# A change to a kernel

A Trainium2 kernel in Tile for eight cores. Each change is traced through the code before it is run; then its result is given, and at the end why.

## The inputs

From the reference program:

~~~python
D_MODEL = 1024
BATCH = 1
SEQ = 512
DEPTH = 2
N_EVEN = (DEPTH + 1) // 2
N_ODD = DEPTH // 2
D_FF = 2816
GRID_W = 64
Q_BLOCK = 128
ROPE_THETA = 10000.0
EPS = 1e-6
MLA_HEADS = 8
MLA_Q_RANK = 256
MLA_KV_RANK = 128
MLA_NOPE = 64
MLA_ROPE = 32
MLA_V = 64
DIFF_HEADS = 8
DIFF_HEAD = 32
AB_SIZES = (MLA_Q_RANK, MLA_KV_RANK, MLA_ROPE,
            DIFF_HEADS * 2 * DIFF_HEAD, DIFF_HEADS * 2 * DIFF_HEAD, DIFF_HEADS * 2 * DIFF_HEAD)
AB_SPLITS = [int(v) for v in np.cumsum(AB_SIZES)[:-1]]
AB_IN = int(sum(AB_SIZES))
AB_CAT = MLA_HEADS * MLA_V + DIFF_HEADS * 2 * DIFF_HEAD
C_HEADS = 16
C_KV_HEADS = 4
C_GROUPS = C_HEADS // C_KV_HEADS
C_HEAD = 64
C_SIZES = (C_HEADS * C_HEAD, C_KV_HEADS * C_HEAD, C_KV_HEADS * C_HEAD)
C_SPLITS = [int(v) for v in np.cumsum(C_SIZES)[:-1]]
C_IN = int(sum(C_SIZES))
kernel_name = "hybrid_mla_diff_axialgqa_macaron"
~~~

The reference program's inputs, by name, type and shape, before any split over the cores:

~~~text
x: bfloat16 [1, 512, 1024]
ffn1_norm: bfloat16 [2, 1024]
ffn1_w_gate: bfloat16 [2, 1024, 2816]
ffn1_w_up: bfloat16 [2, 1024, 2816]
ffn1_w_down: bfloat16 [2, 2816, 1024]
mix_norm: bfloat16 [2, 1024]
ffn2_norm: bfloat16 [2, 1024]
ffn2_w_gate: bfloat16 [2, 1024, 2816]
ffn2_w_up: bfloat16 [2, 1024, 2816]
ffn2_w_down: bfloat16 [2, 2816, 1024]
ab_w_in: bfloat16 [1, 1024, 1952]
mla_q_lora_norm: bfloat16 [1, 256]
mla_w_uq: bfloat16 [1, 256, 768]
mla_kv_lora_norm: bfloat16 [1, 128]
mla_w_ukv: bfloat16 [1, 128, 1024]
mla_q_norm: bfloat16 [1, 96]
mla_k_norm: bfloat16 [1, 96]
diff_q_norm: bfloat16 [1, 32]
diff_k_norm: bfloat16 [1, 32]
diff_lambda_q1: bfloat16 [1, 32]
diff_lambda_k1: bfloat16 [1, 32]
diff_lambda_q2: bfloat16 [1, 32]
diff_lambda_k2: bfloat16 [1, 32]
diff_subln: bfloat16 [1, 64]
ab_w_out: bfloat16 [1, 1024, 1024]
c_w_in: bfloat16 [1, 1024, 1536]
c_q_norm: bfloat16 [1, 64]
c_k_norm: bfloat16 [1, 64]
c_w_out: bfloat16 [1, 1024, 1024]
~~~

## The kernel

This version passes the check below. Parts that the changes do not touch are left out, as marked.

~~~python
import math
import numpy as np
import ml_dtypes
from concourse import mybir, bass
from concourse.kernels.custom_comms.mesh import tile_mesh_einops_device as mesh
BF = mybir.dt.bfloat16
HF = mybir.dt.float16
F32 = mybir.dt.float32
I32 = mybir.dt.int32
ACT = mybir.ActivationFunctionType
ALU = mybir.AluOpType
AX = mybir.AxisListType
GROUPS = [list(range(8))]
EPS = 1e-6
D, FF = 1024, 2816
FS = FF // 8
FCH = [(0, 128), (128, 128), (256, 96)]
NB, TB, TO = 2, 256, 32
MAGIC = 1597463007.0
def input_shard_spec():
    c8 = ("core_a", "core_b", "hbm")
    return {
# ... lines 23 to 50 left out
class Tl:
    def __init__(self, slots, make, name=''):
        self.name = name
        self.slots, self.make, self.t, self.users = slots, make, None, []
    def alloc(self):
        if self.t is None:
            self.t = self.make()
    def __getitem__(self, k):
        self.alloc()
        return self.t[k]
class Slots:
    def __init__(self, n):
        self.n, self.order = n, []
class Op:
    __slots__ = ("eng", "dur", "fn", "preds", "succs", "prio", "end", "left", "tiles", "idx", "lat", "rank")
class Program:
    def __init__(self):
        self.ops, self.last_w, self.readers = [], {}, {}
    def rec(self, eng, dur, fn, r=(), w=(), lat=0.16, rank=None, hold=()):
        op = Op()
        op.eng, op.dur, op.fn, op.lat, op.rank = eng, dur, fn, lat, rank
        op.preds, op.succs, op.idx = set(), [], len(self.ops)
        op.tiles = []
        def norm(k):
            return k if isinstance(k, tuple) else (k, None)
        for k in r:
            k = norm(k)
            self._touch(op, k[0])
            for kk, o in self.last_w.get(k[0], {}).items():
                if kk is None or k[1] is None or kk == k[1]:
                    op.preds.update(o)
            self.readers.setdefault(k[0], {}).setdefault(k[1], []).append(op)
        for k in w:
            k = norm(k)
            self._touch(op, k[0])
            lw = self.last_w.setdefault(k[0], {})
            for kk, o in lw.items():
                if kk is None or k[1] is None or kk == k[1]:
                    op.preds.update(o)
            rd = self.readers.setdefault(k[0], {})
            for kk, o in rd.items():
                if kk is None or k[1] is None or kk == k[1]:
                    op.preds.update(p for p in o if p is not op)
                    rd[kk] = []
            if k[1] is None:
                self.last_w[k[0]] = {None: [op]}
            else:
                lw[k[1]] = [op]
        op.preds.discard(op)
        for k in hold:
            self._touch(op, k)
        self.ops.append(op)
        return op
# ... lines 104 to 109 left out
    def schedule(self):
        ops = self.ops
# ... lines 112 to 118 left out
        free, avail, order = {}, {}, []
# ... lines 120 to 136 left out
        while n < len(ops):
            best = None
            for e, l in avail.items():
                c = [(x, o) for o in l for x in (est(o),) if x is not None]
                if not c:
                    continue
                t0 = min(x for x, _ in c)
                if best is None or t0 < best[0]:
                    best = (t0, c)
            if best is None:
                print([(e, [(o.idx, [k for k, t in NAMES.items() if t in o.tiles and t not in t.slots.order] if False else [(x.name, [u.idx for u in x.slots.order[len(x.slots.order) - x.slots.n].users if u.end is None]) for x in o.tiles if x not in x.slots.order and len(x.slots.order) >= x.slots.n]) for o in l]) for e, l in avail.items()])
            assert best is not None, "schedule stuck"
            t0, c = best
            x, o = min(((x, o) for x, o in c if x <= t0 + 0.03),
                       key=lambda q: (q[1].rank if q[1].rank is not None else 0, -q[1].prio, q[1].idx))
            o.end = x + o.dur
            free[o.eng] = o.end
            avail[o.eng].remove(o)
            for tl in o.tiles:
                if tl not in tl.slots.order:
                    tl.slots.order.append(tl)
            for q in o.succs:
                q.left -= 1
# ... lines 160 to 165 left out
def kernel(tc, ins, outs):
    nc = tc.nc
    out = outs[0]
    P = Program()
    rec = P.rec
# ... lines 171 to 174 left out
    ):
        pid = nc.sync.partition_id()
        slot_tab = {}
        def T(pool, shape, dt, name, bufs=None, tag=None):
            tag = tag or name
            if bufs is None:
                return Tl(None, lambda: pool.tile(shape, dt, name=name))
            if tag not in slot_tab:
                slot_tab[tag] = Slots(bufs)
            assert slot_tab[tag].n == bufs
            return Tl(slot_tab[tag], lambda: pool.tile(shape, dt, name=name, tag=tag, bufs=bufs), name)
        def const(shape, dt, name):
            return T(wp, shape, dt, name)
        def bank(shape, dt, name):
            return T(pp, shape, dt, name, 5, "bank")
        chain, nload = [], [0]
        def load(tl, sub, dst, src, us, paced=True):
            def fn():
                ld = nc.sync.dma_start(out=dst(), in_=src())
                if paced:
                    if len(chain) >= 2:
                        tc.add_manual_dep(
                            ld.ins, chain[-2],
                            mybir.DependencyInfo(mybir.DependencyClass.Sync, mybir.DependencyReason.SCHED_ONLY),
                            reason="pace")
                    chain.append(ld.ins.name)
            nload[0] += 1
            rec("SP", us, fn, w=[(tl, sub)], lat=2.0 if paced else 1.6, rank=nload[0])
        xtok = const([64, D], BF, "xtok")
        load(xtok, None, lambda: xtok[:], lambda: ins["x"][0], 0.6, False)
        ident_d = nc.inline_tensor(np.eye(128, dtype=np.float32).astype(ml_dtypes.bfloat16), name="ident_c")
        idh_d = nc.inline_tensor(np.eye(128, dtype=np.float16), name="identh_c")
        tab_d = nc.inline_tensor(_tables(), name="rope_c")
        ident = const([128, 128], BF, "ident")
        load(ident, None, lambda: ident[:], lambda: ident_d[:, :], 0.4, False)
        grow = const([51, 128], BF, "grow")
        for i, nm in enumerate(("ffn1_norm", "mix_norm", "ffn2_norm")):
            load(grow, i, lambda i=i: grow[16 * i:16 * i + 16, :],
                 lambda nm=nm: ins[nm].rearrange("l (c p) -> (l c) p", p=128), 0.4, False)
        load(grow, 3, lambda: grow[48:50, :], lambda: ins["mla_q_lora_norm"][0].rearrange("(c p) -> c p", p=128), 0.4, False)
        load(grow, 4, lambda: grow[50:51, :], lambda: ins["mla_kv_lora_norm"][:, :], 0.4, False)
        W = {}
        def load_ffn(nm, l, paced=True):
            g = const([128, 8, FS], BF, f"wg_{nm}_{l}")
            u = const([128, 8, FS], BF, f"wu_{nm}_{l}")
            d = const([128, 3, D], BF, f"wd_{nm}_{l}")
            gs = ins[f"{nm}_w_gate"][l].rearrange("(c p) f -> p c f", p=128)
            us = ins[f"{nm}_w_up"][l].rearrange("(c p) f -> p c f", p=128)
            for h in range(2):
                load(g, h, lambda h=h: g[:, 4 * h:4 * h + 4], lambda h=h: gs[:, 4 * h:4 * h + 4], 1.1, paced)
                load(u, h, lambda h=h: u[:, 4 * h:4 * h + 4], lambda h=h: us[:, 4 * h:4 * h + 4], 1.1, paced)
            ds = ins[f"{nm}_w_down"][l]
            load(d, 0, lambda: d[:, 0:2], lambda: ds[0:256].rearrange("(k p) n -> p k n", p=128), 1.5, paced)
            load(d, 1, lambda: d[0:96, 2], lambda: ds[256:352], 0.6, paced)
            W[nm, l] = (g, u, d)
        load_ffn("ffn1", 0, False)
        idh = const([128, 128], HF, "idh")
        load(idh, None, lambda: idh[:], lambda: idh_d[:, :], 0.4, False)
        tab = const([128, 6, 4, 32], F32, "tab")
        load(tab, None, lambda: tab[:], lambda: tab_d[:, :, :, :], 1.2)
        gb = const([128, 320], BF, "gb")
        for i, (nm, lo, hi, o) in enumerate((
            ("diff_q_norm", 0, 32, 0), ("diff_q_norm", 0, 32, 32), ("diff_k_norm", 0, 32, 64), ("diff_k_norm", 0, 32, 96),
            ("mla_k_norm", 64, 96, 128), ("mla_k_norm", 0, 64, 160), ("mla_q_norm", 64, 96, 224), ("mla_q_norm", 0, 64, 256),
        )):
            load(gb, i, lambda o=o, n=hi - lo: gb[:, o:o + n],
                 lambda nm=nm, lo=lo, hi=hi: ins[nm][0, lo:hi].partition_broadcast(128), 0.4, False)
        subl = const([128, 64], BF, "subl")
        load(subl, None, lambda: subl[:], lambda: ins["diff_subln"][0].partition_broadcast(128), 0.4, False)
        lamv = const([128, 4, 32], BF, "lamv")
        for i, nm in enumerate(("diff_lambda_q1", "diff_lambda_k1", "diff_lambda_q2", "diff_lambda_k2")):
            load(lamv, i, lambda i=i: lamv[:, i], lambda nm=nm: ins[nm][0].partition_broadcast(128), 0.4, False)
        wab = const([128, 8, 224], BF, "wab")
        wlat = const([128, 8, 384], BF, "wlat")
        ab = ins["ab_w_in"][0].rearrange("(c p) n -> p c n", p=128)
        load(wlat, None, lambda: wlat[:], lambda: ab[:, :, 0:384], 2.4)
        load(wab, 0, lambda: wab[:, :, 0:64], lambda: ab[:, :, bass.ds(1440 + pid * 64, 64)], 0.8)
        load(wab, 1, lambda: wab[:, :, 64:128], lambda: ab[:, :, bass.ds(416 + pid * 64, 64)], 0.8)
        load(wab, 2, lambda: wab[:, :, 128:192], lambda: ab[:, :, bass.ds(928 + pid * 64, 64)], 0.8)
        load(wab, 3, lambda: wab[:, :, 192:224], lambda: ab[:, :, 384:416], 0.7)
        wuq = const([128, 2, 96], BF, "wuq")
        uq = ins["mla_w_uq"][0].rearrange("(c p) n -> p c n", p=128)
        load(wuq, 0, lambda: wuq[:, :, 0:32], lambda: uq[:, :, 64:96], 0.4)
        load(wuq, 1, lambda: wuq[:, :, 32:96], lambda: uq[:, :, 0:64], 0.4)
        wukv = const([128, 128], BF, "wukv")
        load(wukv, None, lambda: wukv[:], lambda: ins["mla_w_ukv"][0], 0.4)
        wabo = const([128, D], BF, "wabo")
        load(wabo, 0, lambda: wabo[0:64], lambda: ins["ab_w_out"][0, bass.ds(pid * 64, 64), :], 0.5)
        load(wabo, 1, lambda: wabo[64:128], lambda: ins["ab_w_out"][0, bass.ds(512 + pid * 64, 64), :], 0.5)
        load_ffn("ffn2", 0)
        load_ffn("ffn1", 1)
        gc = const([128, 192], BF, "gc")
        for i, (o, nm) in enumerate(((0, "c_q_norm"), (64, "c_q_norm"), (128, "c_k_norm"))):
            load(gc, i, lambda o=o: gc[:, o:o + 64], lambda nm=nm: ins[nm][0].partition_broadcast(128), 0.4)
        wc = const([128, 8, 256], BF, "wc")
        cw = ins["c_w_in"][0].rearrange("(c p) n -> p c n", p=128)
        load(wc, 0, lambda: wc[:, :, 0:64], lambda: cw[:, :, bass.ds(1280 + (pid // 2) * 64, 64)], 0.8)
        load(wc, 1, lambda: wc[:, :, 64:192], lambda: cw[:, :, bass.ds(pid * 128, 128)], 0.8)
        load(wc, 2, lambda: wc[:, :, 192:256], lambda: cw[:, :, bass.ds(1024 + (pid // 2) * 64, 64)], 0.8)
        wco = const([128, D], BF, "wco")
        load(wco, None, lambda: wco[:], lambda: ins["c_w_out"][0], 0.8)
        load_ffn("ffn2", 1)
        def pe(cols, fn, r, w, hold=()):
            rec("PE", cols / 1950.0, fn, r, w, lat=0.2, hold=hold)
        def act(n, fn, r, w, ps=True):
            rec("ACT", (0.055 if ps else 0.1) + n / 1200.0, fn, r, w, lat=0.16)
        def dve(n, fn, r, w, ps=True):
            rec("DVE", (0.07 if ps else 0.065) + n / 960.0, fn, r, w, lat=0.16)
        V = nc.vector
        warm = const([128, 1], F32, "warm")
# ... lines 285 to 288 left out
        def st_tile(shape, dt, name):
            return T(pp, shape, dt, name, 1, "st")
# ... lines 291 to 293 left out
        dve(51, lambda: V.tensor_copy(gall[:], gps[:]), [gps], [gall])
        def gain(nm, l):
            i = ("ffn1_norm", "mix_norm", "ffn2_norm").index(nm)
            return lambda: gall[:, 16 * i + 8 * l:16 * i + 8 * l + 8]
# ... lines 298 to 307 left out
        X = [const([128, 8, TO], F32, f"X{b}") for b in range(NB)]
# ... lines 309 to 314 left out
        act(256, lambda: nc.scalar.copy(X[1][:], xps[:, :, TO:2 * TO]), [xps], [X[1]])
        def norm_own(b, g):
            x = X[b]
            sq = T(ap, [128, 8, TO], HF, "sq", 2)
            act(256, lambda: nc.scalar.activation(sq[:], x[:], ACT.Square, scale=1.0 / 32), [x], [sq], False)
            st = st_tile([128, TO], F32, "stn")
            def stat():
                for c in range(8):
                    nc.tensor.matmul(st[:], ones[:], sq[:, c, :], start=c == 0, stop=c == 7)
            pe(400, stat, [ones, sq], [st])
            xg = T(ap, [128, 8, TO], F32, "xg", 2)
            dve(256, lambda: V.tensor_tensor(xg[:], x[:], g().unsqueeze(2).to_broadcast([128, 8, TO]), op=ALU.mult), [x, gall], [xg], False)
            ms = T(ap, [128, TO], F32, "ms", 2)
            dve(TO, lambda: V.tensor_scalar(ms[:], st[:], EPS, None, op0=ALU.add), [st], [ms])
            y = rsqrt(ms, [128, TO], "n")
            xn = T(ap, [128, 8, TO], HF, "xn", 3)
            dve(256, lambda: V.tensor_tensor(xn[:], xg[:], y[:].unsqueeze(1).to_broadcast([128, 8, TO]), op=ALU.mult), [xg, y], [xn], False)
            return xn
        def gather(xn, name="ev", nch=8, bufs=3):
            ev = T(ap, [128, nch, 8, TO], HF, name, bufs)
            rec("Pool", 0.9 + 1.46 * nch / 8,
                lambda: mesh(tc, ev[:], xn[:], repeat="R p c t -> S p c R t", replica_groups=GROUPS), [xn], [ev], lat=0.2)
            return ev, (lambda: ev[:].rearrange("p c r t -> p c (r t)"))
        def reduce_add(b, part, scale):
            f = T(ap, [128, 8, TO], HF, "f", 2)
            rec("Pool", 0.9 + 2.92,
                lambda: mesh(tc, f[:], part[:], reduce="R p S c t -> S p c t", op=ALU.add, replica_groups=GROUPS), [part], [f], lat=0.2)
            dve(256, lambda: V.scalar_tensor_tensor(X[b][:], f[:], scale, X[b][:], op0=ALU.mult, op1=ALU.add), [f, X[b]], [X[b]], False)
        def evac_part(part, ps, j):
            def views():
                return (part[:, :, 2 * j:2 * j + 2, :].rearrange("p s c t -> p c s t"),
                        ps[:].rearrange("p c (s t) -> p c s t", t=TO))
            if j % 2 == 0:
                act(512, lambda: nc.scalar.copy(*views()), [ps], [(part, j)])
            else:
                dve(512, lambda: V.tensor_copy(*views()), [ps], [(part, j)])
        def ffn(nm, l, xin):
            xt, xT = xin
            wg, wu, wd = W[nm, l]
            aT = T(ap, [128, 3, TB], HF, "aT", 2)
            for k, (f0, fn) in enumerate(FCH):
                gp, up = bank([128, TB], F32, "gp"), bank([128, TB], F32, "up")
                def mm(ps, w, f0=f0, fn=fn):
                    for c in range(8):
                        nc.tensor.matmul(ps[0:fn, :], w[:, c, f0:f0 + fn], xT()[:, c, :], start=c == 0, stop=c == 7)
                pe(2048, lambda gp=gp, mm=mm: mm(gp, wg), [wg, xt], [gp], [up])
                pe(2048, lambda up=up, mm=mm: mm(up, wu), [wu, xt], [up])
                th = T(ap, [128, TB], F32, "th", 6)
                act(TB, lambda th=th, gp=gp, fn=fn: nc.scalar.activation(th[0:fn], gp[0:fn], ACT.Tanh, scale=0.5), [gp], [th])
                dve(TB, lambda th=th, gp=gp, fn=fn: V.scalar_tensor_tensor(
                    th[0:fn], th[0:fn], 1.0, gp[0:fn], op0=ALU.add, op1=ALU.mult), [th, gp], [th])
                dve(TB, lambda th=th, up=up, fn=fn, k=k: V.scalar_tensor_tensor(
                    aT[0:fn, k, :], th[0:fn], 1.0 / 16, up[0:fn], op0=ALU.mult, op1=ALU.mult), [th, up], [(aT, k)])
            part = T(ap, [128, 8, 8, TO], HF, "part", 3)
            for j in range(4):
                ps = bank([128, 2, TB], F32, "yps")
                def mm(j=j, ps=ps):
                    for h in range(2):
                        c = 2 * j + h
                        for k, (f0, fn) in enumerate(FCH):
                            nc.tensor.matmul(ps[:, h, :], wd[0:fn, k, c * 128:(c + 1) * 128], aT[0:fn, k, :],
                                             start=k == 0, stop=k == 2)
                pe(6 * TB, mm, [wd, aT], [ps])
                evac_part(part, ps, j)
            return part
        def project_out(oT, w):
            part = T(ap, [128, 8, 8, TO], HF, "part", 3)
            for j in range(4):
                ps = bank([128, 2, TB], F32, "yps")
                def mm(j=j, ps=ps):
                    for h in range(2):
                        c = 2 * j + h
                        nc.tensor.matmul(ps[:, h, :], w[:, c * 128:(c + 1) * 128], oT[:], start=True, stop=True)
                pe(2 * TB, mm, [w, oT], [ps])
                evac_part(part, ps, j)
            return part
# ... lines 391 to 412 left out
        def build_tables(name, gain_t, nseg, kinds):
            n = nseg * 32
            GC, GS = const([128, 4, n], F32, name + "C"), const([128, 4, n], F32, name + "S")
            for i, (a, b, sc, kind) in enumerate(kinds):
                k = b - a
                for q in range(4):
                    def views(q=q, a=a, b=b):
                        return (gain_t[:, a * 32:b * 32].rearrange("p (s j) -> p s j", j=32),
                                GC[:, q, a * 32:b * 32].rearrange("p (s j) -> p s j", j=32),
                                GS[:, q, a * 32:b * 32].rearrange("p (s j) -> p s j", j=32))
                    if kind is None:
                        def f(views=views, sc=sc):
                            g, oc, os_ = views()
                            V.tensor_scalar(oc, g, sc, None, op0=ALU.mult)
                        dve(k * 32, f, [gain_t], [(GC, (i, q))], False)
                        dve(k * 32, lambda views=views: V.memset(views()[2], 0.0), [], [(GS, (i, q))], False)
                        continue
                    def fc(views=views, sc=sc, q=q, k=k, kind=kind):
                        g, oc, os_ = views()
                        V.scalar_tensor_tensor(oc, g, sc, tab[:, 2 * kind, q, :].unsqueeze(1).to_broadcast([128, k, 32]),
                                               op0=ALU.mult, op1=ALU.mult)
                    dve(k * 32, fc, [gain_t, tab], [(GC, (i, q))], False)
                    for h in range(2):
                        def fs(views=views, sc=sc, q=q, k=k, kind=kind, h=h):
                            g, oc, os_ = views()
                            s = tab[:, 2 * kind + 1, q, 16 * h:16 * h + 16].unsqueeze(1).to_broadcast([128, k, 16])
                            V.scalar_tensor_tensor(os_[:, :, 16 * h:16 * h + 16], g[:, :, 16 - 16 * h:32 - 16 * h], sc, s,
                                                   op0=ALU.mult, op1=ALU.mult)
                        dve(k * 16, fs, [gain_t, tab], [(GS, (i, q, h))], False)
            return GC, GS
        def rope_norm(zs, zb, nseg, q0, groups, weps, GC, GS, outs_):
# ... lines 444 to 475 left out
            for a in range(2):
                for (cost, fn, w) in outs_(a):
                    dve(cost, lambda a=a, fn=fn: fn(t1s[a], y), [t1s[a], y], [w], False)
        ev = [gather(norm_own(b, gain("ffn1_norm", 0))) for b in range(NB)]
        def ffn_stage(nm, l, ev, next_gain, next_fn=None):
            nxt = []
            for b in range(NB):
                part = ffn(nm, l, ev[b])
                reduce_add(b, part, 4.0)
                if next_gain is not None:
                    xn = norm_own(b, next_gain)
                    e = gather(xn)
                    nxt.append((e, next_fn(b, xn)) if next_fn else e)
            return nxt
        lat_w = 1.0 / 16
        def latents(b, xn):
            lp = bank([128, 3, TO], F32, "lp")
            def mm():
                for m in range(3):
                    for c in range(8):
                        nc.tensor.matmul(lp[:, m, :], wlat[:, c, m * 128:(m + 1) * 128], xn[:, c, :], start=c == 0, stop=c == 7)
# ... lines 497 to 510 left out
            y = rsqrt(ms, [128, 2, TO], "l")
            ln = T(ap, [128, 3, TO], HF, "ln", 2)
            dve(64, lambda: V.tensor_tensor(ln[:, 0:2], lg[:, 0:2], y[:, 0:1].to_broadcast([128, 2, TO]), op=ALU.mult), [lg, y], [(ln, 0)], False)
            dve(32, lambda: V.tensor_tensor(ln[:, 2:3], lg[:, 2:3], y[:, 1:2], op=ALU.mult), [lg, y], [(ln, 1)], False)
            return gather(ln, "lev", 3, 2)
        evl = ffn_stage("ffn1", 0, ev, gain("mix_norm", 0), latents)
        sm = (1.0 / 96) ** 0.5
        r32, r96 = 32 ** 0.5, 96 ** 0.5
        GC, GS = build_tables("ab", gb, 10, [
            (0, 2, r32 * 32 ** -0.5, 0), (2, 4, r32, 0), (4, 5, r96, 0), (5, 7, r96, None), (7, 8, r96 * sm, 0), (8, 10, r96 * sm, None)])
        weps = const([128, 6], F32, "weps")
        dve(4, lambda: V.memset(weps[:, 0:4], 32 * EPS), [], [(weps, 0)], False)
# ... lines 523 to 529 left out
        dve(1, lambda: V.scalar_tensor_tensor(nlam[:], lame[:, 1:2], -lam_init, lame[:, 0:1], op0=ALU.add, op1=ALU.subtract), [lame], [nlam], False)
        dve(64, lambda: V.tensor_scalar(sublf[:], subl[:], 1.0 - lam_init, None, op0=ALU.mult), [subl], [sublf], False)
        V0 = const([128, 4, 128], HF, "V0")
        qm, km = const([96, 512], HF, "qm"), const([96, 512], HF, "km")
        dqT, dkT = const([64, 512], HF, "dqT"), const([64, 512], HF, "dkT")
        for b in range(NB):
            (xt, xT), (lt, lT) = evl[b]
            zs = []
            for a in range(2):
                z = bank([128, 448], F32, "z")
                tk = slice(a * 128, (a + 1) * 128)
                def mm1(z=z, tk=tk, xT=xT):
                    for c in range(8):
                        nc.tensor.matmul(z[:, 0:224], xT()[:, c, tk], wab[:, c, :], start=c == 0, stop=c == 7)
                def mm2(z=z, tk=tk, lT=lT):
                    nc.tensor.matmul(z[:, 224:288], lT()[:, 2, tk], wukv[:, 0:64], start=True, stop=True)
                    for c in range(2):
                        nc.tensor.matmul(z[:, 288:384], lT()[:, c, tk], wuq[:, c, :], start=c == 0, stop=c == 1)
                    nc.tensor.matmul(z[:, 384:448], lT()[:, 2, tk], wukv[:, 64:128], start=True, stop=True)
                pe(8 * 224, mm1, [xt, wab], [z])
                pe(420, mm2, [lt, wuq, wukv], [z])
                act(128, lambda z=z, q=2 * b + a: nc.scalar.copy(V0[:, q, 0:64], z[:, 384:448]), [z], [(V0, (b, a, 0))])
                act(128, lambda z=z, q=2 * b + a: nc.scalar.copy(V0[:, q, 64:128], z[:, 0:64]), [z], [(V0, (b, a, 1))])
                zs.append(z)
            qk = T(ap, [128, 2, 320], HF, "qk", 2)
            def outs_(a, qk=qk):
                def g1(t1, y):
                    V.tensor_tensor(qk[:, a, 0:128].rearrange("p (g j) -> p g j", j=32), t1[:, 0:128].rearrange("p (g j) -> p g j", j=32),
                                    y[:, a, 0:4].unsqueeze(2).to_broadcast([128, 4, 32]), op=ALU.mult)
                def g2(t1, y):
                    V.tensor_tensor(qk[:, a, 128:320].rearrange("p (g j) -> p g j", j=96), t1[:, 128:320].rearrange("p (g j) -> p g j", j=96),
                                    y[:, a, 4:6].unsqueeze(2).to_broadcast([128, 2, 96]), op=ALU.mult)
                return [(128, g1, (qk, (a, 0))), (192, g2, (qk, (a, 1)))]
            rope_norm(zs, 64, 10, 2 * b, [(0, 4, 1), (4, 2, 3)], weps, GC, GS, outs_)
            for a in range(2):
                q = 2 * b + a
                tp = bank([128, 4, 128], HF, "tp")
                def tr(tp=tp, qk=qk, a=a):
# ... lines 568 to 570 left out
                    nc.tensor.transpose(tp[0:96, 3, :], qk[:, a, 224:320], idh[:])
                pe(512, tr, [(qk, (a, 0)), (qk, (a, 1)), idh], [tp])
                cs = slice(q * 128, (q + 1) * 128)
                dve(128, lambda tp=tp, cs=cs: V.tensor_copy(dqT[:, cs], tp[0:64, 0, :]), [tp], [(dqT, q)])
                act(128, lambda tp=tp, cs=cs: nc.scalar.copy(dkT[:, cs], tp[0:64, 1, :]), [tp], [(dkT, q)])
                dve(128, lambda tp=tp, cs=cs: V.tensor_copy(km[:, cs], tp[0:96, 2, :]), [tp], [(km, q)])
                act(128, lambda tp=tp, cs=cs: nc.scalar.copy(qm[:, cs], tp[0:96, 3, :]), [tp], [(qm, q)])
        ev = []
        for b in range(NB):
            oT = T(ap, [128, TB], HF, "oT", 2)
            for a in range(2):
                q = 2 * b + a
                cs = slice(q * 128, (q + 1) * 128)
                ot = T(ap, [128, 128], HF, "ot", 4)
                rc = T(ap, [128, 3], F32, "rc", 4)
                o, rs = softmax_pv((qm, q), km, lambda cs=cs: qm[:, cs], lambda: km[:], V0, 0)
# ... lines 587 to 601 left out
                dve(64, lambda ot=ot, d=d, y=y: V.scalar_tensor_tensor(ot[:, 64:128], d[:], y[:], sublf[:], op0=ALU.mult, op1=ALU.mult),
                    [d, y, sublf], [(ot, 1)], False)
                tp = bank([128, 128], HF, "otp")
                pe(128, lambda tp=tp, ot=ot: nc.tensor.transpose(tp[:], ot[:], idh[:]), [ot, idh], [tp])
                act(128, lambda oT=oT, tp=tp, a=a: nc.scalar.copy(oT[:, a * 128:(a + 1) * 128], tp[:]), [tp], [(oT, a)])
            part = project_out(oT, wabo)
            reduce_add(b, part, 1.0)
            ev.append(gather(norm_own(b, gain("ffn2_norm", 0))))
        ev = ffn_stage("ffn2", 0, ev, gain("ffn1_norm", 1))
        ev = ffn_stage("ffn1", 1, ev, gain("mix_norm", 1))
        GC2, GS2 = build_tables("c", gc, 6, [
            (0, 1, 1.0, 1), (1, 2, 1.0, 2), (2, 3, 1.0, 1), (3, 4, 1.0, 2), (4, 5, 8.0, 1), (5, 6, 8.0, 2)])
        weps2 = const([128, 3], F32, "weps2")
        dve(3, lambda: V.memset(weps2[:], 64 * EPS), [], [weps2], False)
        V1 = const([128, 4, 64], HF, "V1")
        cqT, ckT = const([128, 512], HF, "cqT"), const([128, 512], HF, "ckT")
        for b in range(NB):
            xt, xT = ev[b]
            zs = []
            for a in range(2):
                z = bank([128, 256], F32, "zc")
                tk = slice(a * 128, (a + 1) * 128)
                def mm(z=z, tk=tk, xT=xT):
                    for c in range(8):
                        nc.tensor.matmul(z[:], xT()[:, c, tk], wc[:, c, :], start=c == 0, stop=c == 7)
                pe(2048, mm, [xt, wc], [z])
                act(64, lambda z=z, q=2 * b + a: nc.scalar.copy(V1[:, q, :], z[:, 0:64]), [z], [(V1, (b, a))])
                zs.append(z)
            qk = T(ap, [128, 2, 320], HF, "qk", 2)
            def outs_(a, qk=qk):
                def g1(t1, y):
                    V.tensor_tensor(qk[:, a, 0:128].rearrange("p (g j) -> p g j", j=64), t1[:, 0:128].rearrange("p (g j) -> p g j", j=64),
                                    y[:, a, 0:2].unsqueeze(2).to_broadcast([128, 2, 64]), op=ALU.mult)
                def g2(t1, y):
                    V.tensor_scalar(qk[:, a, 128:256].rearrange("p (g j) -> p g j", j=64),
                                    t1[:, 128:192].unsqueeze(1).to_broadcast([128, 2, 64]), y[:, a, 2:3], None, op0=ALU.mult)
                return [(128, g1, (qk, (a, 0))), (128, g2, (qk, (a, 1)))]
            rope_norm(zs, 64, 6, 2 * b, [(0, 3, 2)], weps2, GC2, GS2, outs_)
            for a in range(2):
# ... lines 641 to 643 left out
                def tr(tp=tp, qk=qk, a=a):
                    nc.tensor.transpose(tp[:, 0, :], qk[:, a, 0:128], idh[:])
                    nc.tensor.transpose(tp[:, 1, :], qk[:, a, 128:256], idh[:])
                pe(256, tr, [(qk, (a, 0)), (qk, (a, 1)), idh], [tp])
                dve(128, lambda tp=tp, cs=cs: V.tensor_copy(cqT[:, cs], tp[:, 0, :]), [tp], [(cqT, q)])
                act(128, lambda tp=tp, cs=cs: nc.scalar.copy(ckT[:, cs], tp[:, 1, :]), [tp], [(ckT, q)])
        ev = []
        for b in range(NB):
            oT = T(ap, [128, TB], HF, "oT", 2)
            for a in range(2):
                q = 2 * b + a
                cs = slice(q * 128, (q + 1) * 128)
                ot = T(ap, [128, 128], HF, "ot", 4)
                rc = T(ap, [128, 3], F32, "rc", 4)
                for h in range(2):
# ... lines 659 to 661 left out
                    act(64, lambda ot=ot, o=o, rc=rc, h=h, hp=hp: nc.scalar.activation(ot[:, hp], o[:], ACT.Copy, scale=rc[:, h:h + 1]),
                        [o, (rc, h)], [(ot, h)])
                tp = bank([128, 128], HF, "otp")
                pe(128, lambda tp=tp, ot=ot: nc.tensor.transpose(tp[:], ot[:], idh[:]), [ot, idh], [tp])
                act(128, lambda oT=oT, tp=tp, a=a: nc.scalar.copy(oT[:, a * 128:(a + 1) * 128], tp[:]), [tp], [(oT, a)])
            part = project_out(oT, wco)
            reduce_add(b, part, 1.0)
            ev.append(gather(norm_own(b, gain("ffn2_norm", 1))))
        ffn_stage("ffn2", 1, ev, None)
        for b in range(NB):
            xb = T(ap, [128, 8, TO], BF, "xb", 2)
            dve(256, lambda b=b, xb=xb: V.tensor_copy(xb[:], X[b][:]), [X[b]], [xb], False)
            tp = bank([128, 2, 128], BF, "outp")
            def tr(tp=tp, xb=xb):
                for c in range(8):
                    h = c // 2
                    nc.tensor.transpose(tp[32 * h:32 * h + 32, c % 2, :], xb[:, c, :], ident[:], tile_position=(0, 32 * h))
            pe(1024, tr, [xb, ident], [tp])
            fin = T(ap, [128, 256], BF, "fin", 2)
# ... lines 681 to 688 left out
        order = P.schedule()
        E_ = mybir.EngineType
# ... lines 691 to 696 left out
~~~

## The check

Each version is built for the chip and then run in the instruction-level simulator with its race detector on. The run must end, and the outputs must be finite and agree with the reference within bounds. A version can fail by a data race, a semaphore race, a deadlock, NaN or inf, wrong values, a read of memory that it has not written, or a refusal by the build. The simulator fills memory that was never written with NaN and refuses most reads of bytes that still belong to an earlier tile. Tile gives a tile its slot at its first write; tiles of one tag take their slots in the order in which the code first writes them, while other ready work may be reordered; a deadlock over slots is found when the kernel is built.

## Change 1, to the kernel above

~~~diff
--- before.py
+++ after.py
@@ -66,10 +66,11 @@
 class Program:
     def __init__(self):
         self.ops, self.last_w, self.readers = [], {}, {}
-    def rec(self, eng, dur, fn, r=(), w=(), lat=0.16, rank=None, hold=()):
+        self.phase = 0
+    def rec(self, eng, dur, fn, r=(), w=(), lat=0.16, rank=None, hold=(), after=()):
         op = Op()
-        op.eng, op.dur, op.fn, op.lat, op.rank = eng, dur, fn, lat, rank
-        op.preds, op.succs, op.idx = set(), [], len(self.ops)
+        op.eng, op.dur, op.fn, op.lat, op.rank = eng, dur, fn, lat, self.phase if rank is None else rank
+        op.preds, op.succs, op.idx = set(after), [], len(self.ops)
         op.tiles = []
         def norm(k):
             return k if isinstance(k, tuple) else (k, None)
@@ -143,12 +144,10 @@
                 t0 = min(x for x, _ in c)
                 if best is None or t0 < best[0]:
                     best = (t0, c)
-            if best is None:
-                print([(e, [(o.idx, [k for k, t in NAMES.items() if t in o.tiles and t not in t.slots.order] if False else [(x.name, [u.idx for u in x.slots.order[len(x.slots.order) - x.slots.n].users if u.end is None]) for x in o.tiles if x not in x.slots.order and len(x.slots.order) >= x.slots.n]) for o in l]) for e, l in avail.items()])
             assert best is not None, "schedule stuck"
             t0, c = best
             x, o = min(((x, o) for x, o in c if x <= t0 + 0.03),
-                       key=lambda q: (q[1].rank if q[1].rank is not None else 0, -q[1].prio, q[1].idx))
+                       key=lambda q: (q[1].rank, -q[1].prio, q[1].idx))
             o.end = x + o.dur
             free[o.eng] = o.end
             avail[o.eng].remove(o)
@@ -187,95 +186,56 @@
             return T(wp, shape, dt, name)
         def bank(shape, dt, name):
             return T(pp, shape, dt, name, 5, "bank")
-        chain, nload = [], [0]
-        def load(tl, sub, dst, src, us, paced=True):
+        marks, mark_ops, nload, wait = {}, {}, [0], [None]
+        def load(tl, sub, dst, src, us):
+            key, wait[0] = wait[0], None
             def fn():
                 ld = nc.sync.dma_start(out=dst(), in_=src())
-                if paced:
-                    if len(chain) >= 2:
-                        tc.add_manual_dep(
-                            ld.ins, chain[-2],
-                            mybir.DependencyInfo(mybir.DependencyClass.Sync, mybir.DependencyReason.SCHED_ONLY),
-                            reason="pace")
-                    chain.append(ld.ins.name)
+                if key is not None:
+                    tc.add_manual_dep(
+                        ld.ins, marks[key],
+                        mybir.DependencyInfo(mybir.DependencyClass.Sync, mybir.DependencyReason.SCHED_ONLY),
+                        reason="load")
             nload[0] += 1
-            rec("SP", us, fn, w=[(tl, sub)], lat=2.0 if paced else 1.6, rank=nload[0])
+            rec("SP", us, fn, w=[(tl, sub)], lat=1.6, rank=nload[0], after=() if key is None else (mark_ops[key],))
+        def loads_after(key):
+            wait[0] = key
         xtok = const([64, D], BF, "xtok")
-        load(xtok, None, lambda: xtok[:], lambda: ins["x"][0], 0.6, False)
+        load(xtok, None, lambda: xtok[:], lambda: ins["x"][0], 0.6)
         ident_d = nc.inline_tensor(np.eye(128, dtype=np.float32).astype(ml_dtypes.bfloat16), name="ident_c")
         idh_d = nc.inline_tensor(np.eye(128, dtype=np.float16), name="identh_c")
         tab_d = nc.inline_tensor(_tables(), name="rope_c")
         ident = const([128, 128], BF, "ident")
-        load(ident, None, lambda: ident[:], lambda: ident_d[:, :], 0.4, False)
+        load(ident, None, lambda: ident[:], lambda: ident_d[:, :], 0.4)
         grow = const([51, 128], BF, "grow")
         for i, nm in enumerate(("ffn1_norm", "mix_norm", "ffn2_norm")):
             load(grow, i, lambda i=i: grow[16 * i:16 * i + 16, :],
-                 lambda nm=nm: ins[nm].rearrange("l (c p) -> (l c) p", p=128), 0.4, False)
-        load(grow, 3, lambda: grow[48:50, :], lambda: ins["mla_q_lora_norm"][0].rearrange("(c p) -> c p", p=128), 0.4, False)
-        load(grow, 4, lambda: grow[50:51, :], lambda: ins["mla_kv_lora_norm"][:, :], 0.4, False)
+                 lambda nm=nm: ins[nm].rearrange("l (c p) -> (l c) p", p=128), 0.4)
+        load(grow, 3, lambda: grow[48:50, :], lambda: ins["mla_q_lora_norm"][0].rearrange("(c p) -> c p", p=128), 0.4)
+        load(grow, 4, lambda: grow[50:51, :], lambda: ins["mla_kv_lora_norm"][:, :], 0.4)
         W = {}
-        def load_ffn(nm, l, paced=True):
+        def load_ffn(nm, l):
             g = const([128, 8, FS], BF, f"wg_{nm}_{l}")
             u = const([128, 8, FS], BF, f"wu_{nm}_{l}")
             d = const([128, 3, D], BF, f"wd_{nm}_{l}")
             gs = ins[f"{nm}_w_gate"][l].rearrange("(c p) f -> p c f", p=128)
             us = ins[f"{nm}_w_up"][l].rearrange("(c p) f -> p c f", p=128)
             for h in range(2):
-                load(g, h, lambda h=h: g[:, 4 * h:4 * h + 4], lambda h=h: gs[:, 4 * h:4 * h + 4], 1.1, paced)
-                load(u, h, lambda h=h: u[:, 4 * h:4 * h + 4], lambda h=h: us[:, 4 * h:4 * h + 4], 1.1, paced)
+                load(g, h, lambda h=h: g[:, 4 * h:4 * h + 4], lambda h=h: gs[:, 4 * h:4 * h + 4], 1.1)
+                load(u, h, lambda h=h: u[:, 4 * h:4 * h + 4], lambda h=h: us[:, 4 * h:4 * h + 4], 1.1)
+            W[nm, l] = (g, u, d)
+        def load_down(nm, l):
+            d = W[nm, l][2]
             ds = ins[f"{nm}_w_down"][l]
-            load(d, 0, lambda: d[:, 0:2], lambda: ds[0:256].rearrange("(k p) n -> p k n", p=128), 1.5, paced)
-            load(d, 1, lambda: d[0:96, 2], lambda: ds[256:352], 0.6, paced)
-            W[nm, l] = (g, u, d)
-        load_ffn("ffn1", 0, False)
-        idh = const([128, 128], HF, "idh")
-        load(idh, None, lambda: idh[:], lambda: idh_d[:, :], 0.4, False)
-        tab = const([128, 6, 4, 32], F32, "tab")
-        load(tab, None, lambda: tab[:], lambda: tab_d[:, :, :, :], 1.2)
-        gb = const([128, 320], BF, "gb")
-        for i, (nm, lo, hi, o) in enumerate((
-            ("diff_q_norm", 0, 32, 0), ("diff_q_norm", 0, 32, 32), ("diff_k_norm", 0, 32, 64), ("diff_k_norm", 0, 32, 96),
-            ("mla_k_norm", 64, 96, 128), ("mla_k_norm", 0, 64, 160), ("mla_q_norm", 64, 96, 224), ("mla_q_norm", 0, 64, 256),
-        )):
-            load(gb, i, lambda o=o, n=hi - lo: gb[:, o:o + n],
-                 lambda nm=nm, lo=lo, hi=hi: ins[nm][0, lo:hi].partition_broadcast(128), 0.4, False)
-        subl = const([128, 64], BF, "subl")
-        load(subl, None, lambda: subl[:], lambda: ins["diff_subln"][0].partition_broadcast(128), 0.4, False)
-        lamv = const([128, 4, 32], BF, "lamv")
-        for i, nm in enumerate(("diff_lambda_q1", "diff_lambda_k1", "diff_lambda_q2", "diff_lambda_k2")):
-            load(lamv, i, lambda i=i: lamv[:, i], lambda nm=nm: ins[nm][0].partition_broadcast(128), 0.4, False)
-        wab = const([128, 8, 224], BF, "wab")
-        wlat = const([128, 8, 384], BF, "wlat")
-        ab = ins["ab_w_in"][0].rearrange("(c p) n -> p c n", p=128)
-        load(wlat, None, lambda: wlat[:], lambda: ab[:, :, 0:384], 2.4)
-        load(wab, 0, lambda: wab[:, :, 0:64], lambda: ab[:, :, bass.ds(1440 + pid * 64, 64)], 0.8)
-        load(wab, 1, lambda: wab[:, :, 64:128], lambda: ab[:, :, bass.ds(416 + pid * 64, 64)], 0.8)
-        load(wab, 2, lambda: wab[:, :, 128:192], lambda: ab[:, :, bass.ds(928 + pid * 64, 64)], 0.8)
-        load(wab, 3, lambda: wab[:, :, 192:224], lambda: ab[:, :, 384:416], 0.7)
-        wuq = const([128, 2, 96], BF, "wuq")
-        uq = ins["mla_w_uq"][0].rearrange("(c p) n -> p c n", p=128)
-        load(wuq, 0, lambda: wuq[:, :, 0:32], lambda: uq[:, :, 64:96], 0.4)
-        load(wuq, 1, lambda: wuq[:, :, 32:96], lambda: uq[:, :, 0:64], 0.4)
-        wukv = const([128, 128], BF, "wukv")
-        load(wukv, None, lambda: wukv[:], lambda: ins["mla_w_ukv"][0], 0.4)
-        wabo = const([128, D], BF, "wabo")
-        load(wabo, 0, lambda: wabo[0:64], lambda: ins["ab_w_out"][0, bass.ds(pid * 64, 64), :], 0.5)
-        load(wabo, 1, lambda: wabo[64:128], lambda: ins["ab_w_out"][0, bass.ds(512 + pid * 64, 64), :], 0.5)
-        load_ffn("ffn2", 0)
-        load_ffn("ffn1", 1)
-        gc = const([128, 192], BF, "gc")
-        for i, (o, nm) in enumerate(((0, "c_q_norm"), (64, "c_q_norm"), (128, "c_k_norm"))):
-            load(gc, i, lambda o=o: gc[:, o:o + 64], lambda nm=nm: ins[nm][0].partition_broadcast(128), 0.4)
-        wc = const([128, 8, 256], BF, "wc")
-        cw = ins["c_w_in"][0].rearrange("(c p) n -> p c n", p=128)
-        load(wc, 0, lambda: wc[:, :, 0:64], lambda: cw[:, :, bass.ds(1280 + (pid // 2) * 64, 64)], 0.8)
-        load(wc, 1, lambda: wc[:, :, 64:192], lambda: cw[:, :, bass.ds(pid * 128, 128)], 0.8)
-        load(wc, 2, lambda: wc[:, :, 192:256], lambda: cw[:, :, bass.ds(1024 + (pid // 2) * 64, 64)], 0.8)
-        wco = const([128, D], BF, "wco")
-        load(wco, None, lambda: wco[:], lambda: ins["c_w_out"][0], 0.8)
-        load_ffn("ffn2", 1)
-        def pe(cols, fn, r, w, hold=()):
-            rec("PE", cols / 1950.0, fn, r, w, lat=0.2, hold=hold)
+            load(d, 0, lambda: d[:, 0:2], lambda: ds[0:256].rearrange("(k p) n -> p k n", p=128), 1.5)
+            load(d, 1, lambda: d[0:96, 2], lambda: ds[256:352], 0.6)
+        load_ffn("ffn1", 0)
+        def pe(cols, fn, r, w, hold=(), key=None):
+            def marked():
+                marks[key] = fn().ins.name
+            op = rec("PE", cols / 1950.0, fn if key is None else marked, r, w, lat=0.2, hold=hold)
+            if key is not None:
+                mark_ops[key] = op
         def act(n, fn, r, w, ps=True):
             rec("ACT", (0.055 if ps else 0.1) + n / 1200.0, fn, r, w, lat=0.16)
         def dve(n, fn, r, w, ps=True):
@@ -348,7 +308,7 @@
                 act(512, lambda: nc.scalar.copy(*views()), [ps], [(part, j)])
             else:
                 dve(512, lambda: V.tensor_copy(*views()), [ps], [(part, j)])
-        def ffn(nm, l, xin):
+        def ffn(nm, l, xin, key=None):
             xt, xT = xin
             wg, wu, wd = W[nm, l]
             aT = T(ap, [128, 3, TB], HF, "aT", 2)
@@ -356,8 +316,9 @@
                 gp, up = bank([128, TB], F32, "gp"), bank([128, TB], F32, "up")
                 def mm(ps, w, f0=f0, fn=fn):
                     for c in range(8):
-                        nc.tensor.matmul(ps[0:fn, :], w[:, c, f0:f0 + fn], xT()[:, c, :], start=c == 0, stop=c == 7)
-                pe(2048, lambda gp=gp, mm=mm: mm(gp, wg), [wg, xt], [gp], [up])
+                        i = nc.tensor.matmul(ps[0:fn, :], w[:, c, f0:f0 + fn], xT()[:, c, :], start=c == 0, stop=c == 7)
+                    return i
+                pe(2048, lambda gp=gp, mm=mm: mm(gp, wg), [wg, xt], [gp], [up], key=key if k == 0 else None)
                 pe(2048, lambda up=up, mm=mm: mm(up, wu), [wu, xt], [up])
                 th = T(ap, [128, TB], F32, "th", 6)
                 act(TB, lambda th=th, gp=gp, fn=fn: nc.scalar.activation(th[0:fn], gp[0:fn], ACT.Tanh, scale=0.5), [gp], [th])
@@ -476,11 +437,17 @@
             for a in range(2):
                 for (cost, fn, w) in outs_(a):
                     dve(cost, lambda a=a, fn=fn: fn(t1s[a], y), [t1s[a], y], [w], False)
-        ev = [gather(norm_own(b, gain("ffn1_norm", 0))) for b in range(NB)]
-        def ffn_stage(nm, l, ev, next_gain, next_fn=None):
+        ev = []
+        for b in range(NB):
+            P.phase = b
+            ev.append(gather(norm_own(b, gain("ffn1_norm", 0))))
+        def ffn_stage(nm, l, ev, next_gain, next_fn=None, phase=0, after=None):
             nxt = []
             for b in range(NB):
-                part = ffn(nm, l, ev[b])
+                P.phase = phase + b
+                part = ffn(nm, l, ev[b], key=(nm, l, b))
+                if b == 0 and after is not None:
+                    after()
                 reduce_add(b, part, 4.0)
                 if next_gain is not None:
                     xn = norm_own(b, next_gain)
@@ -513,9 +480,43 @@
             dve(64, lambda: V.tensor_tensor(ln[:, 0:2], lg[:, 0:2], y[:, 0:1].to_broadcast([128, 2, TO]), op=ALU.mult), [lg, y], [(ln, 0)], False)
             dve(32, lambda: V.tensor_tensor(ln[:, 2:3], lg[:, 2:3], y[:, 1:2], op=ALU.mult), [lg, y], [(ln, 1)], False)
             return gather(ln, "lev", 3, 2)
-        evl = ffn_stage("ffn1", 0, ev, gain("mix_norm", 0), latents)
+        idh = const([128, 128], HF, "idh")
+        tab = const([128, 6, 4, 32], F32, "tab")
+        gb = const([128, 320], BF, "gb")
+        subl = const([128, 64], BF, "subl")
+        lamv = const([128, 4, 32], BF, "lamv")
+        wab = const([128, 8, 224], BF, "wab")
+        wlat = const([128, 8, 384], BF, "wlat")
+        wuq = const([128, 2, 96], BF, "wuq")
+        wukv = const([128, 128], BF, "wukv")
+        def early_loads():
+            loads_after(("ffn1", 0, 0))
+            load_down("ffn1", 0)
+            load(idh, None, lambda: idh[:], lambda: idh_d[:, :], 0.4)
+            load(tab, None, lambda: tab[:], lambda: tab_d[:, :, :, :], 1.2)
+            for i, (nm, lo, hi, o) in enumerate((
+                ("diff_q_norm", 0, 32, 0), ("diff_q_norm", 0, 32, 32), ("diff_k_norm", 0, 32, 64), ("diff_k_norm", 0, 32, 96),
+                ("mla_k_norm", 64, 96, 128), ("mla_k_norm", 0, 64, 160), ("mla_q_norm", 64, 96, 224), ("mla_q_norm", 0, 64, 256),
+            )):
+                load(gb, i, lambda o=o, n=hi - lo: gb[:, o:o + n],
+                     lambda nm=nm, lo=lo, hi=hi: ins[nm][0, lo:hi].partition_broadcast(128), 0.4)
+            load(subl, None, lambda: subl[:], lambda: ins["diff_subln"][0].partition_broadcast(128), 0.4)
+            for i, nm in enumerate(("diff_lambda_q1", "diff_lambda_k1", "diff_lambda_q2", "diff_lambda_k2")):
+                load(lamv, i, lambda i=i: lamv[:, i], lambda nm=nm: ins[nm][0].partition_broadcast(128), 0.4)
+            ab = ins["ab_w_in"][0].rearrange("(c p) n -> p c n", p=128)
+            load(wlat, None, lambda: wlat[:], lambda: ab[:, :, 0:384], 2.4)
+            load(wab, 0, lambda: wab[:, :, 0:64], lambda: ab[:, :, bass.ds(1440 + pid * 64, 64)], 0.8)
+            load(wab, 1, lambda: wab[:, :, 64:128], lambda: ab[:, :, bass.ds(416 + pid * 64, 64)], 0.8)
+            load(wab, 2, lambda: wab[:, :, 128:192], lambda: ab[:, :, bass.ds(928 + pid * 64, 64)], 0.8)
+            load(wab, 3, lambda: wab[:, :, 192:224], lambda: ab[:, :, 384:416], 0.7)
+            uq = ins["mla_w_uq"][0].rearrange("(c p) n -> p c n", p=128)
+            load(wuq, 0, lambda: wuq[:, :, 0:32], lambda: uq[:, :, 64:96], 0.4)
+            load(wuq, 1, lambda: wuq[:, :, 32:96], lambda: uq[:, :, 0:64], 0.4)
+            load(wukv, None, lambda: wukv[:], lambda: ins["mla_w_ukv"][0], 0.4)
+        evl = ffn_stage("ffn1", 0, ev, gain("mix_norm", 0), latents, 10, early_loads)
         sm = (1.0 / 96) ** 0.5
         r32, r96 = 32 ** 0.5, 96 ** 0.5
+        P.phase = 15
         GC, GS = build_tables("ab", gb, 10, [
             (0, 2, r32 * 32 ** -0.5, 0), (2, 4, r32, 0), (4, 5, r96, 0), (5, 7, r96, None), (7, 8, r96 * sm, 0), (8, 10, r96 * sm, None)])
         weps = const([128, 6], F32, "weps")
@@ -533,6 +534,7 @@
         qm, km = const([96, 512], HF, "qm"), const([96, 512], HF, "km")
         dqT, dkT = const([64, 512], HF, "dqT"), const([64, 512], HF, "dkT")
         for b in range(NB):
+            P.phase = 20 + b
             (xt, xT), (lt, lT) = evl[b]
             zs = []
             for a in range(2):
@@ -540,13 +542,14 @@
                 tk = slice(a * 128, (a + 1) * 128)
                 def mm1(z=z, tk=tk, xT=xT):
                     for c in range(8):
-                        nc.tensor.matmul(z[:, 0:224], xT()[:, c, tk], wab[:, c, :], start=c == 0, stop=c == 7)
+                        i = nc.tensor.matmul(z[:, 0:224], xT()[:, c, tk], wab[:, c, :], start=c == 0, stop=c == 7)
+                    return i
                 def mm2(z=z, tk=tk, lT=lT):
                     nc.tensor.matmul(z[:, 224:288], lT()[:, 2, tk], wukv[:, 0:64], start=True, stop=True)
                     for c in range(2):
                         nc.tensor.matmul(z[:, 288:384], lT()[:, c, tk], wuq[:, c, :], start=c == 0, stop=c == 1)
                     nc.tensor.matmul(z[:, 384:448], lT()[:, 2, tk], wukv[:, 64:128], start=True, stop=True)
-                pe(8 * 224, mm1, [xt, wab], [z])
+                pe(8 * 224, mm1, [xt, wab], [z], key=("even", b, a))
                 pe(420, mm2, [lt, wuq, wukv], [z])
                 act(128, lambda z=z, q=2 * b + a: nc.scalar.copy(V0[:, q, 0:64], z[:, 384:448]), [z], [(V0, (b, a, 0))])
                 act(128, lambda z=z, q=2 * b + a: nc.scalar.copy(V0[:, q, 64:128], z[:, 0:64]), [z], [(V0, (b, a, 1))])
@@ -575,8 +578,27 @@
                 act(128, lambda tp=tp, cs=cs: nc.scalar.copy(dkT[:, cs], tp[0:64, 1, :]), [tp], [(dkT, q)])
                 dve(128, lambda tp=tp, cs=cs: V.tensor_copy(km[:, cs], tp[0:96, 2, :]), [tp], [(km, q)])
                 act(128, lambda tp=tp, cs=cs: nc.scalar.copy(qm[:, cs], tp[0:96, 3, :]), [tp], [(qm, q)])
+        loads_after(("even", 1, 0))
+        wabo = const([128, D], BF, "wabo")
+        load(wabo, 0, lambda: wabo[0:64], lambda: ins["ab_w_out"][0, bass.ds(pid * 64, 64), :], 0.5)
+        load(wabo, 1, lambda: wabo[64:128], lambda: ins["ab_w_out"][0, bass.ds(512 + pid * 64, 64), :], 0.5)
+        load_ffn("ffn2", 0)
+        load_down("ffn2", 0)
+        load_ffn("ffn1", 1)
+        load_down("ffn1", 1)
+        gc = const([128, 192], BF, "gc")
+        for i, (o, nm) in enumerate(((0, "c_q_norm"), (64, "c_q_norm"), (128, "c_k_norm"))):
+            load(gc, i, lambda o=o: gc[:, o:o + 64], lambda nm=nm: ins[nm][0].partition_broadcast(128), 0.4)
+        wc = const([128, 8, 256], BF, "wc")
+        cw = ins["c_w_in"][0].rearrange("(c p) n -> p c n", p=128)
+        load(wc, 0, lambda: wc[:, :, 0:64], lambda: cw[:, :, bass.ds(1280 + (pid // 2) * 64, 64)], 0.8)
+        load(wc, 1, lambda: wc[:, :, 64:192], lambda: cw[:, :, bass.ds(pid * 128, 128)], 0.8)
+        load(wc, 2, lambda: wc[:, :, 192:256], lambda: cw[:, :, bass.ds(1024 + (pid // 2) * 64, 64)], 0.8)
+        wco = const([128, D], BF, "wco")
+        load(wco, None, lambda: wco[:], lambda: ins["c_w_out"][0], 0.8)
         ev = []
         for b in range(NB):
+            P.phase = 22 + b
             oT = T(ap, [128, TB], HF, "oT", 2)
             for a in range(2):
                 q = 2 * b + a
@@ -607,8 +629,9 @@
             part = project_out(oT, wabo)
             reduce_add(b, part, 1.0)
             ev.append(gather(norm_own(b, gain("ffn2_norm", 0))))
-        ev = ffn_stage("ffn2", 0, ev, gain("ffn1_norm", 1))
-        ev = ffn_stage("ffn1", 1, ev, gain("mix_norm", 1))
+        ev = ffn_stage("ffn2", 0, ev, gain("ffn1_norm", 1), phase=30)
+        ev = ffn_stage("ffn1", 1, ev, gain("mix_norm", 1), phase=40)
+        P.phase = 45
         GC2, GS2 = build_tables("c", gc, 6, [
             (0, 1, 1.0, 1), (1, 2, 1.0, 2), (2, 3, 1.0, 1), (3, 4, 1.0, 2), (4, 5, 8.0, 1), (5, 6, 8.0, 2)])
         weps2 = const([128, 3], F32, "weps2")
@@ -616,6 +639,7 @@
         V1 = const([128, 4, 64], HF, "V1")
         cqT, ckT = const([128, 512], HF, "cqT"), const([128, 512], HF, "ckT")
         for b in range(NB):
+            P.phase = 50 + b
             xt, xT = ev[b]
             zs = []
             for a in range(2):
@@ -623,8 +647,9 @@
                 tk = slice(a * 128, (a + 1) * 128)
                 def mm(z=z, tk=tk, xT=xT):
                     for c in range(8):
-                        nc.tensor.matmul(z[:], xT()[:, c, tk], wc[:, c, :], start=c == 0, stop=c == 7)
-                pe(2048, mm, [xt, wc], [z])
+                        i = nc.tensor.matmul(z[:], xT()[:, c, tk], wc[:, c, :], start=c == 0, stop=c == 7)
+                    return i
+                pe(2048, mm, [xt, wc], [z], key=("odd", b, a))
                 act(64, lambda z=z, q=2 * b + a: nc.scalar.copy(V1[:, q, :], z[:, 0:64]), [z], [(V1, (b, a))])
                 zs.append(z)
             qk = T(ap, [128, 2, 320], HF, "qk", 2)
@@ -647,8 +672,12 @@
                 pe(256, tr, [(qk, (a, 0)), (qk, (a, 1)), idh], [tp])
                 dve(128, lambda tp=tp, cs=cs: V.tensor_copy(cqT[:, cs], tp[:, 0, :]), [tp], [(cqT, q)])
                 act(128, lambda tp=tp, cs=cs: nc.scalar.copy(ckT[:, cs], tp[:, 1, :]), [tp], [(ckT, q)])
+        loads_after(("odd", 1, 0))
+        load_ffn("ffn2", 1)
+        load_down("ffn2", 1)
         ev = []
         for b in range(NB):
+            P.phase = 52 + b
             oT = T(ap, [128, TB], HF, "oT", 2)
             for a in range(2):
                 q = 2 * b + a
@@ -667,8 +696,9 @@
             part = project_out(oT, wco)
             reduce_add(b, part, 1.0)
             ev.append(gather(norm_own(b, gain("ffn2_norm", 1))))
-        ffn_stage("ffn2", 1, ev, None)
+        ffn_stage("ffn2", 1, ev, None, phase=60)
         for b in range(NB):
+            P.phase = 70 + b
             xb = T(ap, [128, 8, TO], BF, "xb", 2)
             dve(256, lambda b=b, xb=xb: V.tensor_copy(xb[:], X[b][:]), [X[b]], [xb], False)
             tp = bank([128, 2, 128], BF, "outp")
~~~

### Trace

1. Hunks in order.
 - `rec` gains `after`, and `rank` defaults to `self.phase`. No memory is touched.
 - `schedule` drops a debug print, and the sort key uses `rank` directly.
 - `load` loses its pacing; one load per `loads_after(key)` gets a dependency on a marked matmul. `load_ffn` loses its `w_down` loads, which move to the new `load_down`. The loads of `idh` through `wco` leave the prologue. `pe` gains `key`.
 - `ffn` gains `key`, and `mm` returns its last matmul.
 - `ffn_stage` gains `phase` and `after`, and calls `after()` once, at `b == 0`.
 - `early_loads` holds the `wd_ffn1_0`, `idh`, `tab`, `gb`, `subl`, `lamv`, `wlat`, `wab`, `wuq` and `wukv` loads. Phase 15 follows.
 - `mm1` returns its matmul under key `("even", b, a)`. The `wabo`, ffn2-0, ffn1-1, `gc`, `wc` and `wco` loads move after the even block's projection.
 - The odd block's `mm` is keyed, and the ffn2-1 loads move after that loop. Phases 30 to 70 are set.
 - Tile shapes, tags and bank counts are unchanged.

2. Rank. Every compute op once compared as 0; it now compares as its phase, for instance 0 or 1 in the first gathers, 10 or 11 in ffn1, 20 to 23 in the even block. Can `None` still meet an integer? `self.phase if rank is None else rank` always yields a number, as `self.phase = 0` is set in `__init__`. The comparison is sound. It picks only among ops that `est` admits within 0.03 of `t0`; `est` and parts of `schedule` are left out, so whether the new priorities can hit "schedule stuck" over slots is not decidable from the printed lines. Nothing printed forces it.

3. Marks. Is `marks[key]` filled before a load's `fn` uses it? `pe` stores `mark_ops[key] = op`, and the load takes `after=(mark_ops[key],)`, which becomes `op.preds = set(after)`. Emission follows `order`, so the mark is emitted first. `marked` needs `fn()` to return an instruction: `mm(gp, wg)` returns `i`, and `mm1` and the odd `mm` return `i`. The keys used are `("ffn1", 0, 0)`, `("even", 1, 0)` and `("odd", 1, 0)`, each recorded before the `load` call that uses it: the first inside `ffn` at `b == 0`, the others in loops already finished. That closes.

4. Could the manual dependency make a cycle? The first load of `early_loads` waits for the gate matmul of ffn1, batch 0, chunk 0. That matmul reads `wg` and the gathered `xt`, whose loads come earlier without a key. The mark does not depend on any load behind it, so this edge alone makes no cycle.

5. Moved reads: who writes each weight before its first recorded read?
 - `wlat`: read in `latents`, which `next_fn(b, xn)` calls after `after()`. The write is recorded first.
 - `wab`, `wuq`, `wukv`, `idh`, `tab`, `gb`: read in the even block or `build_tables`, after `ffn_stage` returns. Fine.
 - `wabo`: loaded before the attention loop that calls `project_out(oT, wabo)`. `wd_ffn2_0` and `wd_ffn1_1` are loaded before phases 30 and 40, and `gc`, `wc`, `wco` before 45 and 50.
 - `wd_ffn2_1`: `load_down("ffn2", 1)` precedes phase 60.
 - `wd_ffn1_0`: its only load is in `early_loads`, and needs a closer look.

6. Trace `ffn_stage("ffn1", 0, ...)`, trip `b = 0`:
 `part = ffn(nm, l, ev[b], key=(nm, l, b))`
 `if b == 0 and after is not None:`
 `    after()`
 Is `ffn` only the gate and up half? No. The same function goes on to `for j in range(4)` with `nc.tensor.matmul(ps[:, h, :], wd[0:fn, k, c * 128:(c + 1) * 128], aT[0:fn, k, :], ...)` and records `pe(6 * TB, mm, [wd, aT], [ps])`. So the four down-projection ops of batch 0 are recorded with a read of `wd` before any op that writes `wd` exists.

7. What does `rec` do with that order? For the read, `self.last_w.get(k[0], {})` is empty for `wd`, so no predecessor is added for it; the four ops join `readers[wd][None]`. Then `load(d, 0, ...)` is recorded with `w=[(d, 0)]`. The loop over `rd.items()` finds `kk is None` and runs `op.preds.update(p for p in o if p is not op)`. The load of `wd[:, 0:2]` thus gets all four down-projection ops as predecessors: a write-after-read edge where a read-after-write edge was needed. Then `rd[kk] = []` empties the list.

8. The second load, `load(d, 1, ...)` for `wd[0:96, 2]`, finds that list empty, and `last_w` holds only key 0, which differs from 1. It has no predecessor on the matmuls, and no key either, since `key, wait[0] = wait[0], None` spent it on the first load. It may be issued early. That helps chunk 2 at most; chunks 0 and 1 still sit behind the matmuls.

9. Could lateness of the matmuls in the schedule rescue it? The edge in step 7 is a predecessor edge in `P`, so the load of chunks 0 and 1 is emitted after all four matmul groups on every schedule. Nor does Tile restore it: it derives dependencies from the traced order, and in that order the read comes first.

10. Concretely, for j = 0, h = 0, k = 0 the stationary operand is `wd[0:128, 0, 0:128]` of a `const` tile, with its own name and no other writer. `grep` over the code gives one writer of those bytes, `lambda: d[:, 0:2]`, later in order. The bytes have never been written. The same holds for k = 1 and for all eight columns c = 0..7. Is the earlier kernel different? There `load_ffn("ffn1", 0, False)` held the down loads in the prologue, ahead of every read.

11. Batch 1: `ffn` for `b = 1` is recorded after `after()`, so its reads take `last_w[wd]` from both loads and are ordered. Only batch 0 of ffn1 is broken, but its result passes through `reduce_add(0, part, 4.0)` into `X[0]` and every later layer.

12. Which form shows first? The read itself precedes any consequence: the bytes that the matmul is to read are unwritten, NaN-filled. A NaN in `part` would be the later symptom (E). A slot deadlock is less apt: `wd` comes from `pool.tile(shape, dt, name=name)` without a shared tag, so no other tile must release it; if load d,1 is emitted early the tile has its slot, and if not, the read meets a tile without any write. No wrong-but-finite outcome is expected.

13. Weighing: the `wd_ffn1_0` read before its load is fixed by `rec`'s recording order and is certain on every schedule; the slot question of step 2 is only possible. The forecast is a refused read of never-written memory in the first down projection of batch 0, with NaN as the nearest alternative.

Verdict before the run: it reads memory that it has not written, or goes out of bounds (chance of passing: 3 in 100).

### Result

The version read memory that it had not written, or went out of bounds.

~~~text
concourse.bass_interp.WorkerFailure: Worker process crashed during simulation: 1 (exit code 1), 2 (exit code 1), 3 (exit code 1), 4 (exit code 1), 5 (exit code 1), 6 (exit code 1), 7 (exit code 1), 8 (exit code 1)
Worker 1 raised RuntimeError: Attempt to read data for sbuf tensor wd_ffn1_0_208 (id: 31) accessed memory that's uninitialized
(The other workers' errors are in this exception's `raised`, and on stderr.)
~~~

## Trying a fix

Steps 6 and 7 found it: wd_ffn1_0 in the message is the tile whose batch-0 down projections are recorded before its loads. A repair can record after() between the gate mark and those reads; inside ffn, after the FCH loop, is the only span that keeps both orders.

~~~diff
--- before.py
+++ after.py
@@ -309,5 +309,5 @@
             else:
                 dve(512, lambda: V.tensor_copy(*views()), [ps], [(part, j)])
-        def ffn(nm, l, xin, key=None):
+        def ffn(nm, l, xin, key=None, after=None):
             xt, xT = xin
             wg, wu, wd = W[nm, l]
@@ -327,4 +327,6 @@
                 dve(TB, lambda th=th, up=up, fn=fn, k=k: V.scalar_tensor_tensor(
                     aT[0:fn, k, :], th[0:fn], 1.0 / 16, up[0:fn], op0=ALU.mult, op1=ALU.mult), [th, up], [(aT, k)])
+            if after is not None:
+                after()
             part = T(ap, [128, 8, 8, TO], HF, "part", 3)
             for j in range(4):
@@ -446,7 +448,5 @@
             for b in range(NB):
                 P.phase = phase + b
-                part = ffn(nm, l, ev[b], key=(nm, l, b))
-                if b == 0 and after is not None:
-                    after()
+                part = ffn(nm, l, ev[b], key=(nm, l, b), after=after if b == 0 else None)
                 reduce_add(b, part, 4.0)
                 if next_gain is not None:
~~~

The mark exists once chunk 0 is recorded, and both wd loads now precede all down projections, so rec gives true read-after-write edges. The gate matmul needs no late load, so no cycle arises. Tiles, tags and slot counts stay the same. The remaining risk is a changed schedule over the shared banks, or a later fault in the moved loads that the crash hid; every other printed load already precedes its reads, so passing is likely. Chance of passing: 87 in 100.

The patched version passed the check.

The run confirms that recording both `wd` loads before the down projections cures the fault, and that the changed schedule completes; the patched version was not run on a chip. The call keeps the mark and gives up nothing the change set out to do. The try's "is the only span that keeps both orders" is false: `after()` would also do inside the loop, right after the first gate `pe`, where `mark_ops[key]` already exists.

## Why change 1 failed

The rule comes from the code: `rec` builds a true dependency only if the write is recorded before the read. In the kernel before the change, `load_ffn("ffn1", 0, False)` in the prologue recorded the down loads ahead of every reader.

A chip would be harmed too (not run): the matmuls precede the load of chunks 0 and 1 in program order and would multiply whatever bytes SBUF held there.

The trace in hindsight. The deciding steps that hold are 6 and 7. Step 8's claim that the second load has no predecessor holds too; that it is emitted early rests on the left-out scheduler and stays open. Step 2's doubt about "schedule stuck" is settled for the failing version, since its simulation began, and for the patched version, which passed. The marks of step 3 worked in both.

To carry over. When a load is moved behind a callback in a recorder that derives dependencies from recording order, check that the callback runs before the first op that reads the tile is recorded, even where that op sits inside a called function, and not only before the caller continues. A load recorded after the read becomes the read's successor, as the first `wd` load did, or gets no edge to it at all, as the second did.
